# Staging of the relative-position-bias rows through DRAM: packed 32-wide layout and contiguous shifted window loads

A Trainium2 kernel in raw Bass, reviewed for correctness before it was run.

## The reference

~~~python
import jax, jax.numpy as jnp
from jax import lax
import numpy as np
D_MODEL = 1024
BATCH = 1
SEQ = 128
DEPTH = 1
DEC_BATCH = 1
DEC_SEQ = 512
PAST_LEN = 256
GRID_W = 64
D_ATTN = D_MODEL // 2
HEAD_DIM = 64
N_HEADS_A = D_ATTN // HEAD_DIM
WIN_ROWS = 8
WIN_COLS = 16
D_POOL = D_MODEL // 4
POOL_WINDOWS = (2, 4, 8, 16)
POOL_GROUP_DIM = D_POOL // len(POOL_WINDOWS)
D_CONV = D_MODEL // 4
CONV_WIDTH = 31
D_MIX = D_ATTN + D_POOL + D_CONV
D_IN = 3 * D_ATTN + D_POOL + 2 * D_CONV
N_EXPERTS = 16
N_GROUPS = 4
EXPERTS_PER_GROUP = N_EXPERTS // N_GROUPS
TOP_K = 2
D_FF = 512
EPS = 1e-6
kernel_name = "hybrid_natten_pool_conformer_moe_diffusion_step"
def rms_norm(x, g):
    xf = x.astype(jnp.float32)
    y = xf * lax.rsqrt(jnp.mean(xf * xf, axis=-1, keepdims=True) + EPS)
    return (y * g.astype(jnp.float32)).astype(x.dtype)
def ada_modulation(cond, w, b):
    m = jax.nn.silu(cond) @ w + b
    return jnp.split(m, 6, axis=-1)
def input_projection(h, w):
    B, L, _ = h.shape
    z = h @ w
    q = z[..., 0:D_ATTN].reshape(B, L, N_HEADS_A, HEAD_DIM)
    k = z[..., D_ATTN:2 * D_ATTN].reshape(B, L, N_HEADS_A, HEAD_DIM)
    v = z[..., 2 * D_ATTN:3 * D_ATTN].reshape(B, L, N_HEADS_A, HEAD_DIM)
    u_pool = z[..., 3 * D_ATTN:3 * D_ATTN + D_POOL]
    u_conv = z[..., 3 * D_ATTN + D_POOL:]
    return q, k, v, u_pool, u_conv
def context_attention(q, k, v):
    B, L = q.shape[:2]
    s = jnp.einsum('blhd,bmhd->bhlm', q, k).astype(jnp.float32) * (HEAD_DIM ** -0.5)
    p = jax.nn.softmax(s, axis=-1).astype(v.dtype)
    return jnp.einsum('bhlm,bmhd->blhd', p, v).reshape(B, L, D_ATTN)
def neighbourhood_attention(q, k, v, k_ctx, v_ctx, rpb):
    B, N, H, Dh = q.shape
    rows = N // GRID_W
    kr = min(WIN_ROWS, rows)
    r = np.arange(rows)
    rs = np.clip(r - kr // 2, 0, rows - kr)
    row_idx = rs[:, None] + np.arange(kr)[None, :]
    col = np.arange(GRID_W)
    cs = np.clip(col - WIN_COLS // 2, 0, GRID_W - WIN_COLS)
    col_mask = (col[None, :] >= cs[:, None]) & (col[None, :] < cs[:, None] + WIN_COLS)
    dr = row_idx - r[:, None] + (WIN_ROWS - 1)
    dc = np.clip(col[None, :] - col[:, None], -(WIN_COLS - 1), WIN_COLS - 1) + (WIN_COLS - 1)
    bias = rpb[:, dr[:, None, :, None], dc[None, :, None, :]]
    qg = q.reshape(B, rows, GRID_W, H, Dh)
    kg = k.reshape(B, rows, GRID_W, H, Dh)[:, row_idx]
    vg = v.reshape(B, rows, GRID_W, H, Dh)[:, row_idx]
    scale = HEAD_DIM ** -0.5
    s_loc = jnp.einsum('brchd,brjkhd->bhrcjk', qg, kg).astype(jnp.float32) * scale + bias.astype(jnp.float32)
    s_loc = jnp.where(col_mask[:, None, :], s_loc, -jnp.inf)
    s_ctx = jnp.einsum('brchd,bmhd->bhrcm', qg, k_ctx).astype(jnp.float32) * scale
    n_loc = kr * GRID_W
    s = jnp.concatenate([s_loc.reshape(B, H, rows, GRID_W, n_loc), s_ctx], axis=-1)
    p = jax.nn.softmax(s, axis=-1).astype(v.dtype)
    p_loc = p[..., :n_loc].reshape(B, H, rows, GRID_W, kr, GRID_W)
    p_ctx = p[..., n_loc:]
    out = (jnp.einsum('bhrcjk,brjkhd->brchd', p_loc, vg)
           + jnp.einsum('bhrcm,bmhd->brchd', p_ctx, v_ctx))
    return out.reshape(B, N, H * Dh)
def multiscale_pool(u, pool_w, pool_scale):
    B, L, C = u.shape
    uf = u.astype(jnp.float32)
    csum = jnp.concatenate([jnp.zeros((B, 1, C), jnp.float32), jnp.cumsum(uf, axis=1)], axis=1)
    t = np.arange(L)
    outs = []
    for g, w in enumerate(POOL_WINDOWS):
        lo = np.clip(t - w // 2, 0, L - 1)
        hi = np.clip(t + w - w // 2 - 1, 0, L - 1)
        cnt = (hi - lo + 1).astype(np.float32)
        sl = slice(g * POOL_GROUP_DIM, (g + 1) * POOL_GROUP_DIM)
        cg = csum[:, :, sl]
        mean = (cg[:, hi + 1] - cg[:, lo]) / jnp.asarray(cnt)[None, :, None]
        diff = (mean - uf[:, :, sl]).astype(u.dtype)
        outs.append(diff @ pool_w[g])
    return jnp.concatenate(outs, axis=-1) * pool_scale
def conformer_conv(u, conv_w, conv_b, ln_g, ln_b, pw_w, pw_b):
    a, g = jnp.split(u, 2, axis=-1)
    y = a * jax.nn.sigmoid(g)
    y = lax.conv_general_dilated(
        y, conv_w[:, None, :].astype(y.dtype), window_strides=(1,),
        padding=[(CONV_WIDTH // 2, CONV_WIDTH // 2)],
        dimension_numbers=('NWC', 'WIO', 'NWC'), feature_group_count=D_CONV) + conv_b
    yf = y.astype(jnp.float32)
    mu = jnp.mean(yf, axis=-1, keepdims=True)
    var = jnp.mean((yf - mu) ** 2, axis=-1, keepdims=True)
    yn = (yf - mu) * lax.rsqrt(var + EPS) * ln_g.astype(jnp.float32) + ln_b.astype(jnp.float32)
    yn = jax.nn.silu(yn).astype(u.dtype)
    return yn @ pw_w + pw_b
def mix_and_project(a, u_pool, u_conv, pool_w, pool_scale, conv_w, conv_b, ln_g, ln_b, pw_w, pw_b, w_out):
    m = jnp.concatenate([
        a,
        multiscale_pool(u_pool, pool_w, pool_scale),
        conformer_conv(u_conv, conv_w, conv_b, ln_g, ln_b, pw_w, pw_b)], axis=-1)
    return m @ w_out
def grouped_moe(h, w_router, b_router, w_gate, w_up, w_down):
    B, L, D = h.shape
    t = h.reshape(B * L, D)
    aff = jax.nn.sigmoid((t @ w_router).astype(jnp.float32))
    sel = aff + b_router.astype(jnp.float32)
    gscore = lax.top_k(sel.reshape(-1, N_GROUPS, EXPERTS_PER_GROUP), 2)[0].sum(-1)
    gbest = jnp.argmax(gscore, axis=-1)
    in_group = (jnp.arange(N_EXPERTS) // EXPERTS_PER_GROUP)[None, :] == gbest[:, None]
    _, idx = lax.top_k(jnp.where(in_group, sel, -jnp.inf), TOP_K)
    wsel = jnp.take_along_axis(aff, idx, axis=-1)
    wsel = wsel / jnp.sum(wsel, axis=-1, keepdims=True)
    gate = jnp.sum(jax.nn.one_hot(idx, N_EXPERTS, dtype=jnp.float32) * wsel[..., None], axis=1)
    hid = jax.nn.silu(jnp.einsum('td,edf->tef', t, w_gate)) * jnp.einsum('td,edf->tef', t, w_up)
    y = jnp.einsum('tef,efd->td', hid * gate[:, :, None].astype(hid.dtype), w_down)
    return y.reshape(B, L, D)
def setup_inputs(seed: int = 0) -> dict:
    key = jax.random.key(seed)
    ks = jax.random.split(key, 32)
    def nrm(k, shape, s):
        return jax.random.normal(k, shape, jnp.float32) * s
    return {
        "x_prompt": nrm(ks[0], (BATCH, SEQ, D_MODEL), 1.0),
        "x_sample": nrm(ks[1], (DEC_BATCH, DEC_SEQ, D_MODEL), 1.0),
        "cache_k": nrm(ks[2], (DEC_BATCH, DEPTH, PAST_LEN, N_HEADS_A, HEAD_DIM), 1.0),
        "cache_v": nrm(ks[3], (DEC_BATCH, DEPTH, PAST_LEN, N_HEADS_A, HEAD_DIM), 1.0),
        "c": nrm(ks[4], (DEC_BATCH, D_MODEL), 1.0),
        "c_ctx": nrm(ks[5], (D_MODEL,), 1.0),
        "w_ada": nrm(ks[6], (DEPTH, D_MODEL, 6 * D_MODEL), 0.5 * D_MODEL ** -0.5),
        "b_ada": nrm(ks[7], (DEPTH, 6 * D_MODEL), 0.02),
        "norm1_g": 1.0 + nrm(ks[8], (DEPTH, D_MODEL), 0.1),
        "norm2_g": 1.0 + nrm(ks[9], (DEPTH, D_MODEL), 0.1),
        "w_in": nrm(ks[10], (DEPTH, D_MODEL, D_IN), D_MODEL ** -0.5),
        "w_out": nrm(ks[11], (DEPTH, D_MIX, D_MODEL), D_MIX ** -0.5),
        "rpb": nrm(ks[12], (DEPTH, N_HEADS_A, 2 * WIN_ROWS - 1, 2 * WIN_COLS - 1), 0.1),
        "pool_w": nrm(ks[13], (DEPTH, len(POOL_WINDOWS), POOL_GROUP_DIM, POOL_GROUP_DIM), POOL_GROUP_DIM ** -0.5),
        "pool_scale": 1.0 + nrm(ks[14], (DEPTH, D_POOL), 0.1),
        "conv_w": nrm(ks[15], (DEPTH, CONV_WIDTH, D_CONV), CONV_WIDTH ** -0.5),
        "conv_b": nrm(ks[16], (DEPTH, D_CONV), 0.02),
        "conv_ln_g": 1.0 + nrm(ks[17], (DEPTH, D_CONV), 0.1),
        "conv_ln_b": nrm(ks[18], (DEPTH, D_CONV), 0.02),
        "conv_pw_w": nrm(ks[19], (DEPTH, D_CONV, D_CONV), D_CONV ** -0.5),
        "conv_pw_b": nrm(ks[20], (DEPTH, D_CONV), 0.02),
        "w_router": nrm(ks[21], (D_MODEL, N_EXPERTS), D_MODEL ** -0.5),
        "b_router": nrm(ks[22], (N_EXPERTS,), 0.01),
        "moe_w_gate": nrm(ks[23], (DEPTH, N_EXPERTS, D_MODEL, D_FF), D_MODEL ** -0.5),
        "moe_w_up": nrm(ks[24], (DEPTH, N_EXPERTS, D_MODEL, D_FF), D_MODEL ** -0.5),
        "moe_w_down": nrm(ks[25], (DEPTH, N_EXPERTS, D_FF, D_MODEL), D_FF ** -0.5),
        "final_g": 1.0 + nrm(ks[26], (D_MODEL,), 0.1),
    }
def reference(x_prompt, x_sample, cache_k, cache_v, c, c_ctx, w_ada, b_ada, norm1_g, norm2_g,
              w_in, w_out, rpb, pool_w, pool_scale, conv_w, conv_b, conv_ln_g, conv_ln_b,
              conv_pw_w, conv_pw_b, w_router, b_router, moe_w_gate, moe_w_up, moe_w_down, final_g):
    xp = x_prompt
    xs = x_sample
    new_k, new_v = [], []
    for l in range(DEPTH):
        sh1, sc1, g1, sh2, sc2, g2 = ada_modulation(c_ctx, w_ada[l], b_ada[l])
        h = rms_norm(xp, norm1_g[l]) * (1.0 + sc1) + sh1
        q, k, v, u_pool, u_conv = input_projection(h, w_in[l])
        a = context_attention(q, k, v)
        xp = xp + g1 * mix_and_project(a, u_pool, u_conv, pool_w[l], pool_scale[l], conv_w[l], conv_b[l],
                                       conv_ln_g[l], conv_ln_b[l], conv_pw_w[l], conv_pw_b[l], w_out[l])
        h2 = rms_norm(xp, norm2_g[l]) * (1.0 + sc2) + sh2
        xp = xp + g2 * grouped_moe(h2, w_router, b_router, moe_w_gate[l], moe_w_up[l], moe_w_down[l])
        new_k.append(k)
        new_v.append(v)
        sh1, sc1, g1, sh2, sc2, g2 = [m[:, None, :] for m in ada_modulation(c, w_ada[l], b_ada[l])]
        h = rms_norm(xs, norm1_g[l]) * (1.0 + sc1) + sh1
        q, k, v, u_pool, u_conv = input_projection(h, w_in[l])
        a = neighbourhood_attention(q, k, v, cache_k[:, l], cache_v[:, l], rpb[l])
        xs = xs + g1 * mix_and_project(a, u_pool, u_conv, pool_w[l], pool_scale[l], conv_w[l], conv_b[l],
                                       conv_ln_g[l], conv_ln_b[l], conv_pw_w[l], conv_pw_b[l], w_out[l])
        h2 = rms_norm(xs, norm2_g[l]) * (1.0 + sc2) + sh2
        xs = xs + g2 * grouped_moe(h2, w_router, b_router, moe_w_gate[l], moe_w_up[l], moe_w_down[l])
    y_prompt = rms_norm(xp, final_g)
    y_sample = rms_norm(xs, final_g)
    new_cache_k = jnp.stack(new_k, axis=1)
    new_cache_v = jnp.stack(new_v, axis=1)
    return (y_prompt, y_sample, new_cache_k, new_cache_v)
_drawn_inputs = setup_inputs
def setup_inputs(seed=0):
    import zlib
    import numpy as np
    out = dict(_drawn_inputs(seed))
    spreads = {}
    factors = {'cache_k': 3.01,
     'rpb': 8.0,
     'pool_scale': 2.688,
     'conv_b': 6.061,
     'conv_ln_g': 2.879,
     'conv_ln_b': 6.258,
     'conv_pw_b': 8.0}
    for name, (base, spread) in spreads.items():
        noise = np.random.default_rng([zlib.crc32(name.encode()), seed]).standard_normal(out[name].shape)
        drawn = base * np.exp(spread * noise) if base else spread * noise
        out[name] = __import__('jax').numpy.asarray(drawn.astype(out[name].dtype))
    for name, factor in factors.items():
        out[name] = (out[name] * factor).astype(out[name].dtype)
    return out
~~~

## The kernel before

This version passed the check below.

Parts that the change does not touch are left out, as marked.

~~~python
from contextlib import ExitStack
import numpy as np
import concourse.bass as bass
from concourse import mybir
from concourse.alu_op_type import AluOpType as ALU
ACT = mybir.ActivationFunctionType
F32 = mybir.dt.float32
U32 = mybir.dt.uint32
I32 = mybir.dt.int32
AX = mybir.AxisListType
P = 128
D = 1024
KD = D // P
NCTX = 128
NLAT = 512
NTOK = NLAT + NCTX
TT = NTOK // P
ROWS, COLS = 8, 64
G, GC = 8, 8
H, DH = 8, 64
DA = H * DH
PAST = 256
WR, WC = 8, 16
NE, NG, EPG = 16, 4, 4
DFF = 512
FC = DFF // P
TAPS = 31
HALO = TAPS // 2
EPS = 1e-6
NEG = -1e30
PADP = 8
LP = NLAT + 2 * PADP + NCTX + 2 * PADP
LC = NLAT + 2 * HALO + NCTX + 2 * HALO
CTXP = NLAT + 2 * PADP
CTXC = NLAT + 2 * HALO
NACC = LC - 2 * HALO
CAP = [P] * 6 + [96] * 6 + [64] * 4
VISIT = [0, 1, 12, 2, 6, 7, 13, 3, 8, 9, 14, 4, 10, 11, 5, 15]
# ... lines 39 to 44 left out
MAXOV = most_overflow()
MAXOV += MAXOV % 2
NT = NE + MAXOV + 2
BIG = NE + MAXOV
RING = 6
CW = [("ident", P), ("tri", P), ("ones", P), ("iota", P), ("tok", TT), ("tie", 16),
# ... lines 51 to 55 left out
CWID = _o
VR = [("c_ctx", 8), ("c", 8), ("norm1_g", 8), ("b_ada", 48)]
# ... lines 58 to 62 left out
NVEC = _o
# ... lines 64 to 67 left out
NCW = _o
def shape_constants():
# ... lines 70 to 90 left out
    put("thr", P * np.arange(8)[None, :])
    gq, qc = p // 64, p % 8
    k = np.arange(256)
    gk, kc = k // 64, k % 8
    m = np.zeros((P, 3, 256))
    for v, t in enumerate((0, 1, 3)):
        qcol = (2 * t + gq) * 8 + qc
        kcol = (2 * t - 1 + gk) * 8 + kc
        cs = np.clip(qcol - WC // 2, 0, COLS - WC)
# ... lines 100 to 103 left out
def fill_plan():
# ... lines 105 to 112 left out
    plan += [(("g", m), "A") for m in range(2)] + [(("gc",), "A"), (("adT", 4), "A"), (("ada", 5), "A")]
    plan += [(("q", m), "A") for m in range(4)] + [(("qc",), "A"), (("adT", 5), "A"), (("ada", 6), "A")]
    plan += [(("ck", i), "A") for i in range(2)]
    plan += [(("k", m), "A") for m in range(4)] + [(("kc",), "A"), (("adT", 6), "A"), (("ada", 7), "A")]
# ... lines 117 to 141 left out
LAG = 2
PAIRS = 4 * H
STEPS = PAIRS + 6
BESIDE = {1: ("pw", 0), 2: ("pw", 1), 3: ("pwc",), 4: ("ada", 9), 5: ("adT", 9), 7: ("ada", 10), 8: ("adT", 10),
          10: ("ada", 11), 11: ("adT", 11), 18: ("modT",), PAIRS: ("Sc", 0), PAIRS + 1: ("Sc", 1), PAIRS + 4: ("wo", 0, 0)}
PLAN = fill_plan()
NTH = {key: n for n, (key, _) in enumerate(PLAN)}
ASIDE = {("ada", 1): 6, ("adT", 1): 7, ("ada", 3): 6, ("adT", 3): 7}
BANK = {key: ASIDE.get(key, n % RING) for key, n in NTH.items()}
WHO = {key: who for key, who in PLAN}
TURN = {key: sum(1 for k, w in PLAN[:n + 1] if w == who) for n, (key, who) in enumerate(PLAN)}
LAST = {3: ("pac",), 4: ("gc",), 0: ("qc",), 1: ("kc",), 2: ("vc",)}
ORDER = [("ada", 0), ("ada", 2), ("in", 3), ("ada", 1), ("ada", 3), ("in", 4), ("ada", 4), ("ada", 5), ("in", 0),
         ("ada", 6), ("in", 1), ("in", 2), ("ada", 7), ("ada", 8), ("ada", 9), ("ada", 10), ("ada", 11), ("out", 0),
         ("out", 1)]
SLOT = [0, 1, 2, 0, 1, 0, 1, 2, 1, 0, 2, 1, 0, 2, 1, 0, 2, 1, 0]
LOADS = [(key, key if key[0] == "ada" else LAST[key[1]] if key[0] == "in" else ("wo", TT - 1, 1)) for key in ORDER]
LOADNO = {key: n for n, (key, _) in enumerate(LOADS)}
NLOAD = len(LOADS)
BEFORE = [max([p for p in range(n) if SLOT[p] == SLOT[n]], default=None) for n in range(NLOAD)]
EVEN = SLOT[-3:]
EVEN_BASE = [SLOT.count(s) for s in EVEN]
def build(nc, t):
    ctx = ExitStack()
    def sb(name, shape, dt=F32):
        return ctx.enter_context(nc.sbuf_tensor(name, shape, dt))
    def sem(name):
        return ctx.enter_context(nc.semaphore(name))
    bank = [ctx.enter_context(nc.psum_tensor(f"bank{i}", [P, 512], F32)) for i in range(8)]
# ... lines 171 to 199 left out
    bc = ra[:, 0:4096].rearrange("p (b n) -> p b n", b=4)
    cuts, o = [], 0
    for n in (4 * NTOK, 4 * 640, 4 * PAST, 4 * NCTX, 4 * 520, 520, 2 * 520, 512, H * 256, 1024, 2048, 1024):
        cuts.append(rb[:, o:o + n])
        o += n
    assert o <= 16984
    qT, kT, kcT, kpT = (v.rearrange("p (m n) -> p m n", m=4) for v in cuts[0:4])
    vl = cuts[4].rearrange("p (j h e) -> p j h e", j=4, h=H)
    vp = cuts[5].rearrange("p (h e) -> p h e", h=H)
    vc = cuts[6].rearrange("p (j h e) -> p j h e", j=2, h=H)
    at = cuts[7]
    raw = cuts[8].rearrange("p (h r w) -> p h r w", h=H, r=8)
    bm = cuts[9].rearrange("p (b n) -> p b n", b=4)
    pr = cuts[10].rearrange("p (b n) -> p b n", b=4)
    pts = cuts[11].rearrange("p (b n) -> p b n", b=2)
    hT0 = cuts[9].rearrange("p (k n) -> p k n", k=KD)
    ckr = cuts[10][:, 0:1024].rearrange("p (j n) -> p j n", j=2)
    odd = rb[:, 0:12288].rearrange("p (q n) -> p q n", q=3)
    bc2 = rb[:, 12288:14336].rearrange("p (b n) -> p b n", b=2)
# ... lines 219 to 233 left out
    mrow = re[0:64, 5312:5440]
    vrow, cwrow, rprow = re[:, 5000:5128], re[:, 5128:5256], re[:, 5256:5304]
    h2T = re[:, 0:5120].rearrange("p (k n) -> p k n", k=KD)
    xg = rc[:, 0:2048].rearrange("p (b n) -> p b n", b=2)
# ... lines 238 to 246 left out
    S = {n: sem(n) for n in """cst_in vec_in cw_in small_in poolw_in cachek_in cachev_in rpb_in rpad_out rwin_out raw_in bc_in bc2_in
# ... lines 248 to 252 left out
        first_ready x2_ready ssq3_ready ms3_ready sqrt3_ready rms3_ready xn3_ready out_ready last_ready out_done
        zeros_ready zeros_out moe_stored over_stored gi_seen xg_seen gi_ready dve_chain pool_chain act_chain""".split()}
    w_slot = [sem(f"w_slot{i}") for i in range(3)]
    w_odd = [sem(f"w_odd{i}") for i in range(3)]
# ... lines 257 to 273 left out
    def group(ap):
        return ap.rearrange("p (r g c) -> p g r c", r=ROWS, g=G)
    def ungroup(ap):
        return ap.rearrange("p (g r c) -> p g r c", r=ROWS, g=G)
    def ge(eng, s, n):
        if not (isinstance(n, int) and n <= 0):
# ... lines 280 to 310 left out
    def _(sp):
        sp.dma_start(cst[:, :], t["consts"]).then_inc(S["cst_in"], 16)
        for n, (key, _) in enumerate(LOADS):
            for i in range(TT) if n == 0 else ():
                if i < 4:
                    for g in range(2):
                        sp.dma_start(x[64 * g:64 * g + 64, i, :],
                                     t["x_sample"][0].rearrange("(r g c) d -> g r c d", r=ROWS, g=G)[2 * i + g]).then_inc(x_in[i], 16)
                else:
                    sp.dma_start(x[:, 4, :], t["x_prompt"][0]).then_inc(x_in[4], 16)
# ... lines 321 to 337 left out
            if n == 9:
                sp.wait_ge(S["zeros_ready"], 1)
                for q in range(NE, BIG):
                    sp.dma_start(t["yd"][q * P:(q + 1) * P, :], cuts[11]).then_inc(S["zeros_out"], 16)
                for q in range(NE):
                    if CAP[q] < P:
                        sp.dma_start(t["yd"][q * P + CAP[q]:(q + 1) * P, :], cuts[11][0:P - CAP[q], :]).then_inc(S["zeros_out"], 16)
            k, w = src.shape[1], src.shape[2]
            sp.dma_start(slots[:, SLOT[n], 0:k * w].rearrange("p (k n) -> p k n", k=k), src).then_inc(w_slot[SLOT[n]], 16)
# ... lines 347 to 419 left out
        for c in range(TT):
# ... lines 421 to 424 left out
            if c < 4:
                for g in range(2):
                    sp.dma_start(t["y_sample"][0].rearrange("(r g c) d -> g r c d", r=ROWS, g=G)[2 * c + g],
                                 fy[64 * g:64 * g + 64, c, 1, :]).then_inc(S["out_done"], 16)
            else:
# ... lines 430 to 432 left out
    def _(act):
# ... lines 434 to 490 left out
        for m in range(4):
            b = filled(act, "q", m)
            evac(qT[:, m, 0:NLAT], b[:, :], scale=DH ** -0.5)
        b = filled(act, "qc")
        evac(qT[:, :, NLAT:NTOK], b[:, :].rearrange("p (m n) -> p m n", m=4), scale=DH ** -0.5)
        adT(5)
# ... lines 497 to 647 left out
    def _(dve):
# ... lines 649 to 778 left out
        W = ra[:, 4736:5120]
# ... lines 780 to 814 left out
                                        float(k), in_g, ALU.is_equal, ALU.mult))
        link(v.tensor_tensor(sel2, hot[:, 0], hot[:, 1], ALU.add))
        v.memset(before[:, 0:NE], 0.0)
        link(v.tensor_copy(before[:, NE:2 * NE], sel2[:, 0:NE]))
        for c in range(1, TT):
            ins = v.tensor_tensor(before[:, (c + 1) * NE:(c + 2) * NE], before[:, c * NE:(c + 1) * NE],
                                  sel2[:, c * NE:(c + 1) * NE], ALU.add)
            if c < TT - 1:
                link(ins)
        ins.then_inc(S["route_ready"], 1)
        two = pa_[:, 64:64 + 2 * n]
        def pick(dst, vals):
            w = two.rearrange("p (k i e) -> p k i e", k=2, i=TT)
            link(v.tensor_tensor(w, hot.rearrange("p k (i e) -> p k i e", i=TT),
                                 vals.unsqueeze(1).to_broadcast([P, 2, TT, NE]), ALU.mult))
            link(v.tensor_reduce(dst, w, AX.X, ALU.add))
        q10 = pb_[:, 0:160].rearrange("p (q k i) -> p q k i", q=16, k=2)
        ex, rk, ofs, jt, row, til, ov, tt_, sl = (q10[:, q] for q in range(9))
        room = re[:, 4096:5120]
        no_later = room[:, 592:848].rearrange("p (e f) -> p e f", f=NE)
        link(v.tensor_tensor(no_later, K("iota")[:, 0:NE].unsqueeze(1).to_broadcast([P, NE, NE]),
                             K("iota")[:, 0:NE].unsqueeze(2).to_broadcast([P, NE, NE]), ALU.is_le))
        b = filled(dve, "rank")
        rank, rows = cnt, misc[:, 0:NE]
        v.tensor_copy(rows, b[:, 2 * n:2 * n + NE])
        link(v.tensor_copy(rank, b[:, 0:n]))
        v.tensor_tensor(rank, rank, b[:, n:2 * n], ALU.add).then_inc(S["evac_d"], 1)
        emptied(dve, "rank")
        tab = room[:, 0:48].rearrange("p (t e) -> p t e", t=3)
        base, capy, off = tab[:, 0], tab[:, 1], tab[:, 2]
        key, excess, nov, upto, small = (room[:, o:o + NE] for o in (48, 64, 80, 96, 112))
        pairs = room[:, 128:128 + 196].rearrange("p (a b) -> p a b", a=14)
        order, late = base[:, 2:NE], small[:, 2:NE]
        link(v.memset(small, 0.0))
        link(v.tensor_copy(base[:, 0:2], K("iota")[:, 0:2]))
        link(v.scalar_tensor_tensor(key, rows, float(NE), K("iota")[:, 0:NE], ALU.mult, ALU.subtract))
        link(v.tensor_tensor(pairs, key[:, 2:NE].unsqueeze(1).to_broadcast([P, 14, 14]),
                             key[:, 2:NE].unsqueeze(2).to_broadcast([P, 14, 14]), ALU.is_gt))
        link(v.tensor_reduce(order, pairs, AX.X, ALU.add))
        link(v.tensor_scalar(late, order, 4.0, -32.0, ALU.is_ge, ALU.mult))
        link(v.tensor_scalar(capy[:, 2:NE], order, 10.0, -32.0, ALU.is_ge, ALU.mult))
        link(v.tensor_tensor(capy[:, 2:NE], capy[:, 2:NE], late, ALU.add))
        link(v.memset(capy[:, 0:2], 0.0))
        link(v.tensor_scalar(capy, capy, float(P), None, ALU.add))
        link(v.tensor_scalar(order, order, 2.0, None, ALU.add))
        link(v.tensor_tensor(excess, rows, capy, ALU.subtract))
        over5 = room[:, 128:208].rearrange("p (e q) -> p e q", q=5)
        link(v.tensor_tensor(over5, excess.unsqueeze(2).to_broadcast([P, NE, 5]),
                             K("thr")[:, 0:5].unsqueeze(1).to_broadcast([P, NE, 5]), ALU.is_gt))
        link(v.tensor_reduce(nov, over5, AX.X, ALU.add))
        sums = room[:, 336:592].rearrange("p (e f) -> p e f", f=NE)
        link(v.tensor_tensor(sums, nov.unsqueeze(1).to_broadcast([P, NE, NE]),
                             no_later, ALU.mult))
        link(v.tensor_reduce(upto, sums, AX.X, ALU.add))
        link(v.tensor_tensor(off, upto, nov, ALU.subtract))
        pick(rk, three(rank))
        hits = room[:, 336:816].rearrange("p (t a e) -> p t a e", t=3, e=NE)
        link(v.tensor_tensor(hits, hot.rearrange("p k (i e) -> p (k i) e", e=NE).unsqueeze(1).to_broadcast([P, 3, 2 * TT, NE]),
                             tab.unsqueeze(2).to_broadcast([P, 3, 2 * TT, NE]), ALU.mult))
        of3 = room[:, 816:846].rearrange("p (t a) -> p t a", t=3)
        link(v.tensor_reduce(of3, hits, AX.X, ALU.add))
        bs, cp, ofs = (of3[:, q].rearrange("p (k i) -> p k i", k=2) for q in range(3))
        link(v.tensor_tensor(ov, rk, cp, ALU.subtract))
        over4 = room[:, 928:968].rearrange("p (a q) -> p a q", q=4)
        link(v.tensor_tensor(over4, ov.rearrange("p k i -> p (k i)").unsqueeze(2).to_broadcast([P, 2 * TT, 4]),
                             K("thr")[:, 1:5].unsqueeze(1).to_broadcast([P, 2 * TT, 4]), ALU.is_ge))
        link(v.tensor_reduce(jt.rearrange("p k i -> p (k i)"), over4, AX.X, ALU.add))
        link(v.tensor_scalar(ov, ov, 0.0, None, ALU.is_ge))
        link(v.scalar_tensor_tensor(sl, jt, float(P), cp, ALU.mult, ALU.add))
        link(v.tensor_tensor(sl, sl, ov, ALU.mult))
        link(v.tensor_tensor(row, rk, sl, ALU.subtract))
        link(v.tensor_tensor(tt_, ofs, jt, ALU.add))
        link(v.scalar_tensor_tensor(tt_, tt_, float(NE), bs, ALU.add, ALU.subtract))
        link(v.tensor_tensor(tt_, tt_, ov, ALU.mult))
        link(v.tensor_tensor(til, bs, tt_, ALU.add))
        link(v.scalar_tensor_tensor(sl, til, float(P), row, ALU.mult, ALU.add))
        link(v.tensor_copy(slot_u[:, :, :], sl))
        th = tilehot.rearrange("p (k c) n -> p k c n", k=2)
        link(v.tensor_tensor(th, K("iota")[:, 0:NT].unsqueeze(1).unsqueeze(1).to_broadcast([P, 2, TT, NT]),
                             til.unsqueeze(3).to_broadcast([P, 2, TT, NT]), ALU.is_equal))
        v.tensor_tensor(th, th, K("tok").unsqueeze(1).unsqueeze(3).to_broadcast([P, 2, TT, NT]),
                        ALU.mult).then_inc(S["tiles_hot"], 1)
        for k in range(2):
            v.tensor_tensor(rowhot[:, k * TT:(k + 1) * TT, :], K("iota").unsqueeze(1).to_broadcast([P, TT, P]),
                            row[:, k].unsqueeze(2).to_broadcast([P, TT, P]), ALU.is_equal).then_inc(S["rows_hot"], 1)
        b = filled(dve, "table")
        evac(ridx[:, :], b[:, 0:NT])
        names = room[:, 968:968 + 1 + MAXOV + 14]
        link(v.tensor_copy(names[:, 0:1], upto[:, 15:16]))
        tv = pa_[:, 64:64 + MAXOV * NE].rearrange("p (j e) -> p j e", j=MAXOV)
        jj = K("iota")[:, 0:MAXOV].unsqueeze(2).to_broadcast([P, MAXOV, NE])
        def row16(ap):
            return ap.unsqueeze(1).to_broadcast([P, MAXOV, NE])
        tu = W[:, 0:MAXOV * NE].rearrange("p (j e) -> p j e", j=MAXOV)
        link(v.tensor_tensor(tv, jj, row16(off), ALU.is_ge))
        link(v.tensor_tensor(tu, jj, row16(upto), ALU.is_lt))
        link(v.tensor_tensor(tv, tv, tu, ALU.mult))
        link(v.tensor_tensor(tv, tv, row16(K("iota")[:, 0:NE]), ALU.mult))
        link(v.tensor_reduce(names[:, 1:1 + MAXOV], tv, AX.X, ALU.add))
        link(v.tensor_tensor(pairs, K("iota")[:, 2:NE].unsqueeze(2).to_broadcast([P, 14, 14]),
                             base[:, 2:NE].unsqueeze(1).to_broadcast([P, 14, 14]), ALU.is_equal))
        link(v.tensor_tensor(pairs, pairs, K("iota")[:, 2:NE].unsqueeze(1).to_broadcast([P, 14, 14]), ALU.mult))
        link(v.tensor_reduce(names[:, 1 + MAXOV:], pairs, AX.X, ALU.add))
        v.tensor_copy(oi[:, 0:1 + MAXOV + 14], names).then_inc(S["oi_ready"], 1)
        pf = ra[:, 4096:4160].rearrange("p (b n) -> p b n", b=2)
        for k in range(2):
            link(v.tensor_tensor(tmp, aff, hot[:, k], ALU.mult))
            link(v.tensor_reduce(wts[:, k, :], three(tmp), AX.X, ALU.add))
        link(v.tensor_tensor(pf[:, 1, 0:TT], wts[:, 0, :], wts[:, 1, :], ALU.add))
        link(v.reciprocal(pf[:, 1, 8:8 + TT], pf[:, 1, 0:TT]))
        for k in range(2):
            link(v.tensor_tensor(wts[:, k, :], wts[:, k, :], pf[:, 1, 8:8 + TT], ALU.mult))
        def xt_out(i, b):
            c = cap(turn(i, b))
            dve.wait_ge(S["xt_full"], i * 4 + (2 * b + 2))
            ge(dve, "gu_full", i * 4 + (2 * b - 2))
            v.tensor_copy(xt[:, b, 4:8, 0:c],
                          bank[1][:, :].rearrange("p (k n) -> p k n", k=4)[:, :, 0:c]).then_inc(S["xt_evac_d"], 1)
        def tiles(i, b):
            c = cap(turn(i, b))
            dve.wait_ge(S["silu_done"], i * 2 + (b + 1))
            dve.wait_ge(S["gu_full"], i * 4 + (2 * b + 2))
            ge(dve, "hidT_full", i * 4 + (2 * b - 2))
            for cols in {P: (slice(0, 256), slice(256, 512)), 96: (slice(0, 256), slice(256, 384)),
                         64: (slice(0, 128), slice(128, 256))}[c]:
                v.tensor_tensor(hid[:, b, cols], gs[:, b, cols], bank[3][:, cols], ALU.mult).then_inc(S["hid_done"], 1)
            dve.wait_ge(S["hidT_full"], i * 4 + (2 * b + 2))
            ge(dve, "y_full", i * 4 + (2 * b - 2))
            a, w = {P: (256, 256), 96: (256, 128), 64: (128, 128)}[c]
            v.tensor_copy(hidT[:, b, a:a + w], bank[7][:, 0:w]).then_inc(S["hidT_evac_d"], 1)
            xt_out(i + b, 1 - b)
            dve.wait_ge(S["y_full"], i * 4 + (2 * b + 2))
            ge(dve, y_out[b], y_stored(i, b))
            a, w = (256, 256) if c == 64 else (512, 256 if c == 96 else 512)
            v.tensor_copy(yo[:, b, a:a + w], bank[5][:, 0:w]).then_inc(S["y_evac_d"], 1)
        xt_out(0, 0)
        over_tiles(dve, tiles)
        def mean_square(c):
            dve.wait_ge(S["ssq3_ready"], c + 1)
            v.tensor_scalar(ss[:, 0, c:c + 1], ss[:, 0, c:c + 1], 1.0 / D, EPS, ALU.mult, ALU.add).then_inc(S["ms3_ready"], 1)
        def inverse(c):
            dve.wait_ge(S["sqrt3_ready"], c + 1)
            v.reciprocal(ss[:, 2, c:c + 1], ss[:, 1, c:c + 1]).then_inc(S["rms3_ready"], 1)
        dve.wait_ge(S["bcend_in"], 16 * 3)
        for c in range(TT):
            dve.wait_ge(S["first_ready"], c + 1)
            link(v.scalar_tensor_tensor(fy[:, c, 0, :], fy[:, c, 1, :], wts[:, 1, c:c + 1], fy[:, c, 0, :],
                                        ALU.mult, ALU.add))
            if c >= 1:
                mean_square(c - 1)
            link(v.tensor_tensor(fy[:, c, 0, :], fy[:, c, 0, :], bc[:, 0 if c < 4 else 1, :], ALU.mult))
            if c >= 1:
                inverse(c - 1)
            v.tensor_tensor(x[:, c, :], x[:, c, :], fy[:, c, 0, :], ALU.add).then_inc(S["x2_ready"], 1)
        mean_square(TT - 1)
        inverse(TT - 1)
        dve.wait_ge(S["rms3_ready"], TT)
        v.scalar_tensor_tensor(fy[:, TT - 1, 1, :], x[:, TT - 1, :], ss[:, 2, TT - 1:TT], bc[:, 2, :],
                               ALU.mult, ALU.mult).then_inc(S["last_ready"], 1)
    @block.gpsimd
    def _(pool):
        link = chained(pool, "pool_chain")
        g = nc.gpsimd
        g.memset(cond[:, :, :], 0.0).then_inc(S["cond_zero"], 1)
        link(g.memset(rprow[0:120, :], 0.0))
        pool.dma_start(rprow[0:120, 8:8 + 31], t["rpb"][0].rearrange("h a b -> (h a) b")).then_inc(S["rpb_in"], 16)
        pool.dma_start(cwrow[0:2 * TAPS, :], t["conv_w"][0].rearrange("k (m p) -> (k m) p", p=P)).then_inc(S["cw_in"], 16)
        for name, rows in VR2:
            src = t[name]
            if len(src.shape) == 2:
                src = src[0]
            o = VO[name][0]
            pool.dma_start(cwrow[o:o + rows, :], src.rearrange("(a p) -> a p", p=P)).then_inc(S["cw_in"], 16)
        g.memset(poolw[:, :, :], 0.0).then_inc(S["rpad_ready"], 1)
        g.memset(vl[:, :, :, DH:DH + 1], 1.0)
        g.memset(vc[:, :, :, DH:DH + 1], 1.0)
        g.memset(vp[:, :, DH:DH + 1], 1.0).then_inc(S["ones_ready"], 1)
        g.memset(rc[:, 0:2 * LP], 0.0).then_inc(S["pads_ready"], 1)
        g.memset(cuts[11], 0.0).then_inc(S["zeros_ready"], 1)
        pool.wait_ge(S["rpad_ready"], 1)
        for q in range(4):
            a, m = 64 * (q % 2), q // 2
            pool.dma_start(poolw[a:a + 64, m, a:a + 64], t["pool_w"][0, q]).then_inc(S["poolw_in"], 16)
        pool.wait_ge(S["rpb_in"], 16)
        pool.dma_start(t["rpad"], rprow[0:120, :]).then_inc(S["rpad_out"], 16)
        filled(pool, "xT", TT - 1, 1)
        g.memset(re[:, 0:e0], 0.0).then_inc(S["pads_ready"], 1)
        def modulation(vec, a=0, n=KD):
            emptied(pool, "adT", 2 * vec + (a + n) // 4 - 1)
            m = mod[:, vec, :, a:a + n]
            def both(rows):
                return rows.unsqueeze(1).to_broadcast([P, 2, n])
            ins = g.tensor_tensor(m, m, both(V("b_ada")[:, 8 * vec + a:8 * vec + a + n]), ALU.add)
            if vec in (1, 4):
                link(ins)
                link(g.tensor_scalar(m, m, 1.0, None, ALU.add))
                ins = g.tensor_tensor(m, m, both(V("norm1_g" if vec == 1 else "norm2_g")[:, a:a + n]), ALU.mult)
            ins.then_inc(S["mod_ready"], 1)
        pool.wait_ge(S["evac_d"], 1)
        for a in (0, 4):
            modulation(0, a, 4)
            modulation(1, a, 4)
        pool.wait_ge(S["h_ready"], KD)
        g.tensor_copy(hT0[:, :, 0:64], hT[:, :, NLAT - 64:NLAT])
        g.tensor_copy(hT0[:, :, 64:128], hT[:, :, 0:64]).then_inc(S["h0_ready"], 1)
        pool.wait_ge(S["rpad_out"], 16)
        rp = t["rpad"].rearrange("(h a) w -> h a w", h=H)
        for qr in range(ROWS):
            pool.dma_start(t["rwin"][qr], rp[:, 7 - qr:15 - qr, :]).then_inc(S["rwin_out"], 16)
        pool.wait_ge(S["rwin_out"], 16 * ROWS)
        for gq in range(2):
            for qc in range(GC):
                a = 15 - 8 * gq - qc
                pool.dma_start(cuts[8][64 * gq + qc:64 * gq + 64:8, :].rearrange("p (n w) -> p n w", w=32),
                               t["rwin"].rearrange("q h a w -> q (h a) w")[:, :, a:a + 32]).then_inc(S["raw_in"], 16)
        emptied(pool, "pac")
        seg = ((PADP, 0, NLAT), (CTXP + PADP, NLAT, NCTX))
        def mean(src, m, half):
            p = slice(64 * half, 64 * half + 64)
            for a, b, w in seg:
                link(g.tensor_scalar(df[p, m, b:b + w], src[p, m, a:a + w], K("invw")[p, m:m + 1], None, ALU.mult))
        pool.wait_ge(S["cst_in"], 16)
        link(g.tensor_tensor(s1[:, :, 1:LP], up[:, :, 0:LP - 1], up[:, :, 1:LP], ALU.add))
        mean(s1, 0, 0)
        link(g.tensor_tensor(s2[:, :, 2:LP - 1], s1[:, :, 1:LP - 2], s1[:, :, 3:LP], ALU.add))
        mean(s2, 0, 1)
        link(g.tensor_tensor(s1[:, :, 4:LP - 3], s2[:, :, 2:LP - 5], s2[:, :, 6:LP - 1], ALU.add))
        mean(s1, 1, 0)
        link(g.tensor_tensor(s2[:, :, 8:LP - 7], s1[:, :, 4:LP - 11], s1[:, :, 12:LP - 3], ALU.add))
        mean(s2, 1, 1)
        edge = K("edge").rearrange("p (m s n) -> p m s n", m=2, s=2)
        for a, b, w in seg:
            link(g.tensor_tensor(df[:, :, b:b + 8], df[:, :, b:b + 8], edge[:, :, 0, :], ALU.mult))
            link(g.tensor_tensor(df[:, :, b + w - 8:b + w], df[:, :, b + w - 8:b + w], edge[:, :, 1, :], ALU.mult))
            ins = g.tensor_tensor(df[:, :, b:b + w], df[:, :, b:b + w], up[:, :, a:a + w], ALU.subtract)
        ins.then_inc(S["df_ready"], 1)
        modulation(2)
        modulation(3)
        emptied(pool, "vc")
        pool.dma_start(t["new_v"][0, 0], vp[:, :, 0:DH]).then_inc(S["vcache_out"], 16)
        emptied(pool, "ko")
        pool.dma_start(t["new_k"][0, 0].rearrange("n h e -> n (h e)"), at).then_inc(S["kcache_out"], 16)
        def row(vec, who):
            r = (2 * vec + who) * KD
            return t["modr"][r:r + KD, :].rearrange("a b -> (a b)").unsqueeze(0).to_broadcast([P, D])
        pool.wait_ge(S["raw_in"], 16 * 16)
        for s in range(PAIRS):
            if s >= 4:
                pool.wait_ge(S["smax_done"], s - 3)
            tile, h = s // H, s % H
            var = (0, 1, 1, 2)[tile]
            g.tensor_tensor(bm[:, s % 4, :].rearrange("p (g r c) -> p g r c", g=4, r=8),
                            raw[:, h, :, :].rearrange("p r (g c) -> p g r c", g=4),
                            K("mask")[:, 256 * var:256 * var + 256].rearrange("p (g r c) -> p g r c", g=4, r=8),
                            ALU.add).then_inc(S["bm_ready"], 1)
            if s == 11:
                modulation(4)
            if s == 16:
                modulation(5)
            if s == 22:
                emptied(pool, "modT")
                pool.dma_start(t["modr"], mrow).then_inc(S["mrow_out"], 16)
            if s == 25:
                pool.wait_ge(S["mrow_out"], 16)
                for q, (vec, who) in enumerate(((0, 1), (0, 0), (2, 1), (1, 1))):
                    pool.dma_start(bc[:, q, :], row(vec, who)).then_inc(S["bc_in"], 16)
        emptied(pool, "aT", 4)
        for q, vec in enumerate((2, 1)):
            pool.dma_start(bc2[:, q, :], row(vec, 0)).then_inc(S["bc2_in"], 16)
        for i in range(TT):
            if i < TT - 1:
                pool.wait_ge(S["hn_ready"], i + 1)
                g.tensor_tensor(h2[:, i % 2, :], h2[:, i % 2, :], bc[:, 3, :], ALU.add).then_inc(S["h2_ready"], 1)
                pool.wait_ge(S["h2_ready"], i + 1)
            else:
                pool.wait_ge(S["h2_last"], 1)
            pool.dma_start(t["h2d"][i * P:(i + 1) * P, :], h2[:, i % 2, :]).then_inc(h2_out[i % 2], 16)
        for q, src in enumerate((row(3, 1), row(3, 0), t["final_g"].rearrange("(a n) -> a n", a=1).to_broadcast([P, D]))):
            pool.dma_start(bc[:, q, :], src).then_inc(S["bcend_in"], 16)
        pool.wait_ge(h2_out[0], 16 * 3)
        pool.wait_ge(h2_out[1], 16 * 2)
        emptied(pool, "table")
        def gather(b, tile):
            c, at_n = P, bass.ds(tile, 1)
            if isinstance(tile, int):
                c, at_n = cap(tile), slice(place(tile), place(tile) + 1)
            g.tensor_copy(gi[:, b:b + 1], ridx[:, at_n]).then_inc(S["gi_ready"], 1)
            pool.wait_ge(S["gi_ready"], tile + 1)
            pool.sem_inc(S["gi_seen"], 1)
            g.indirect_dma_start(xg[0:c, b, :], None, t["h2d"],
                                 bass.IndirectOffsetOnAxis(ap=gi[0:c, b:b + 1], axis=0)).then_inc(xg_in[b], 16)
        gather(0, 0)
        gather(1, 1)
        def tiles(i, b):
            pool.wait_ge(S["xt_full"], i * 4 + (2 * b + 2))
            gather(b, i * 2 + (2 + b))
        def overflow(i, b):
            tiles(i, b)
            pool.wait_ge(xg_in[b], i * 16 + 32)
            pool.sem_inc(S["xg_seen"], 1)
        over_tiles(pool, tiles, overflow)
        for b in range(2):
            pool.wait_ge(xg_in[b], 16 * (NE // 2 + 1))
        pool.wait_ge(S["moe_stored"], 1)
        for c in range(TT):
            for k in range(2):
                g.indirect_dma_start(fy[:, c, k, :], None, t["yd"],
                                     bass.IndirectOffsetOnAxis(ap=slot_u[:, k, c:c + 1], axis=0)).then_inc(fy_in[c], 16)
        pool.wait_ge(S["bcend_in"], 48)
        for c in range(TT - 1):
            pool.wait_ge(S["xn3_ready"], c + 1)
            g.tensor_tensor(fy[:, c, 1, :], fy[:, c, 1, :], bc[:, 2, :], ALU.mult).then_inc(S["out_ready"], 1)
        pool.wait_ge(S["vcache_out"], 16)
    @block.tensor
    def _(pe):
        mm = nc.tensor.matmul
        def take(*key):
            n = NTH[key]
            if key in ASIDE:
                if key[1] == 3:
                    emptied(pe, key[0], 1)
            elif n >= RING:
                emptied(pe, *PLAN[n - RING][0])
            return bank[BANK[key]]
        def give(ins):
            ins.then_inc(S["psum_full"], 1)
        def slot(*key):
            n = LOADNO[key]
            pe.wait_ge(w_slot[SLOT[n]], 16 * SLOT[:n + 1].count(SLOT[n]))
            return slots[:, SLOT[n], :]
        def transposes(key, tiles):
            b = take(*key)
            for q, ap in enumerate(tiles):
                ins = nc.tensor.transpose(b[:, q * P:(q + 1) * P], ap, ident)
            give(ins)
        pe.wait_ge(S["vec_in"], 16 * len(VR))
        pe.wait_ge(S["cst_in"], 16)
        b = take("vec")
        give(nc.tensor.transpose(b[:, 0:NVEC], vrow[0:NVEC, :], ident[0:NVEC, 0:NVEC]))
        def ada(j):
            w = slot("ada", j).rearrange("p (k n) -> p k n", k=KD)
            if j == 0:
                pe.wait_ge(S["cond_ready"], 1)
            b = take("ada", j)
            for k in range(KD):
                for q in range(4):
                    ins = mm(b[32 * q:32 * q + 32, 0:P], cond[:, k, :], w[:, k, q * P:(q + 1) * P],
                             start=k == 0, stop=k == KD - 1)
            give(ins)
        def keep_warm(n):
            for _ in range(n):
                mm(bank[7][:, 0:P], ident, ident, start=True, stop=True)
        def adT(j):
            emptied(pe, "ada", j)
            b = take("adT", j)
            give(nc.tensor.transpose(b[:, 0:P], adr[:, :], ident))
        for i in range(TT):
            pe.wait_ge(S["xn_ready"], i + 1)
            for hf in range(2):
                transposes(("xT", i, hf), [xn[:, i % 2, (4 * hf + q) * P:(4 * hf + q + 1) * P] for q in range(4)])
        for j in (0, 2):
            ada(j)
            adT(j)
        pe.wait_ge(S["cw_in"], 16 * (len(VR2) + 1))
        b = take("cw")
        give(nc.tensor.transpose(b[:, 0:NCW], cwrow[0:NCW, :], ident[0:NCW, 0:NCW]))
        def project(load, latent, prompt, width=512, begun=0):
            w = slot("in", load)[:, 0:KD * width].rearrange("p (k n) -> p k n", k=KD)
            n = width // P
            for m in range(n):
                b = bank[BANK[latent, m]] if begun else take(latent, m)
                for k in range(begun, KD):
                    if begun and m == 0:
                        pe.wait_ge(S["h_ready"], k + 1)
                    ins = mm(b[:, :], w[:, k, m * P:(m + 1) * P], hT[:, k, 0:NLAT], start=k == 0, stop=k == KD - 1)
                give(ins)
            b = take(prompt)
            for m in range(n):
                for k in range(KD):
                    ins = mm(b[:, m * P:(m + 1) * P], w[:, k, m * P:(m + 1) * P], hT[:, k, NLAT:NTOK],
# ... lines 1195 to 1217 left out
        ada(5)
        project(0, "q", "qc")
        adT(5)
        ada(6)
# ... lines 1222 to 1485 left out
_INS = ["x_prompt", "x_sample", "cache_k", "cache_v", "c", "c_ctx", "w_ada", "b_ada", "norm1_g", "norm2_g", "w_in",
        "w_out", "rpb", "pool_w", "pool_scale", "conv_w", "conv_b", "conv_ln_g", "conv_ln_b", "conv_pw_w",
        "conv_pw_b", "w_router", "b_router", "moe_w_gate", "moe_w_up", "moe_w_down", "final_g"]
_OUTS = [("y_prompt", (1, NCTX, D)), ("y_sample", (1, NLAT, D)), ("new_k", (1, 1, NCTX, H, DH)),
         ("new_v", (1, 1, NCTX, H, DH))]
_SCRATCH = [("h2d", (NTOK, D)), ("yd", (BIG * P, D)), ("modr", (64, P)), ("rpad", (120, 48)), ("rwin", (8, H, 8, 48))]
def kernel(**inputs):
# ... lines 1493 to 1497 left out
    for name in _INS + ["consts"]:
        a = shape_constants() if name == "consts" else _np.ascontiguousarray(inputs[name])
        arrays[f"in_{name}"] = a
        t[name] = nc.dram_tensor(f"in_{name}", a.shape, F32, kind="ExternalInput").ap()
    for name, shape in _OUTS:
        t[name] = nc.dram_tensor(f"out_{name}", shape, F32, kind="ExternalOutput").ap()
    for name, shape in _SCRATCH:
        t[name] = nc.dram_tensor(f"scratch_{name}", shape, F32, kind="Internal").ap()
# ... lines 1506 to 1509 left out
~~~

## The change

The bias table is stored in rows of 32 floats instead of 48, and the eight row windows are packed back to back in the flat scratch tensor `rwin`, starting at element 8. Each shifted window load is then one contiguous 2048-float run per partition, `flat[a:a+16384]`, instead of 64 short strided runs. Columns that spill into a neighbouring row lie outside the attention window and get the large negative mask. The lead-in and the tail of the flat buffer are filled with zeros from `cuts[11]`.

~~~diff
--- before.py
+++ after.py
@@ -976,9 +976,9 @@
         link = chained(pool, "pool_chain")
         g = nc.gpsimd
         g.memset(cond[:, :, :], 0.0).then_inc(S["cond_zero"], 1)
         link(g.memset(rprow[0:120, :], 0.0))
-        pool.dma_start(rprow[0:120, 8:8 + 31], t["rpb"][0].rearrange("h a b -> (h a) b")).then_inc(S["rpb_in"], 16)
+        pool.dma_start(rprow[0:120, 0:31], t["rpb"][0].rearrange("h a b -> (h a) b")).then_inc(S["rpb_in"], 16)
         pool.dma_start(cwrow[0:2 * TAPS, :], t["conv_w"][0].rearrange("k (m p) -> (k m) p", p=P)).then_inc(S["cw_in"], 16)
         for name, rows in VR2:
             src = t[name]
             if len(src.shape) == 2:
@@ -1018,16 +1018,21 @@
         g.tensor_copy(hT0[:, :, 0:64], hT[:, :, NLAT - 64:NLAT])
         g.tensor_copy(hT0[:, :, 64:128], hT[:, :, 0:64]).then_inc(S["h0_ready"], 1)
         pool.wait_ge(S["rpad_out"], 16)
         rp = t["rpad"].rearrange("(h a) w -> h a w", h=H)
+        flat = t["rwin"].rearrange("q h a w -> (q h a w)")
+        pool.wait_ge(S["zeros_ready"], 1)
+        pool.dma_start(flat[0:8].unsqueeze(0), cuts[11][0:1, 0:8]).then_inc(S["rwin_out"], 16)
+        pool.dma_start(flat[16400:24576].rearrange("(a b) -> a b", a=8), cuts[11][0:8, 0:1022]).then_inc(S["rwin_out"], 16)
         for qr in range(ROWS):
-            pool.dma_start(t["rwin"][qr], rp[:, 7 - qr:15 - qr, :]).then_inc(S["rwin_out"], 16)
-        pool.wait_ge(S["rwin_out"], 16 * ROWS)
+            pool.dma_start(flat[8 + 2048 * qr:8 + 2048 * qr + 2048].rearrange("(h a w) -> h a w", h=H, a=8),
+                           rp[:, 7 - qr:15 - qr, 0:32]).then_inc(S["rwin_out"], 16)
+        pool.wait_ge(S["rwin_out"], 16 * (ROWS + 2))
         for gq in range(2):
             for qc in range(GC):
                 a = 15 - 8 * gq - qc
-                pool.dma_start(cuts[8][64 * gq + qc:64 * gq + 64:8, :].rearrange("p (n w) -> p n w", w=32),
-                               t["rwin"].rearrange("q h a w -> q (h a) w")[:, :, a:a + 32]).then_inc(S["raw_in"], 16)
+                pool.dma_start(cuts[8][64 * gq + qc:64 * gq + 64:8, :],
+                               flat[a:a + 16384].rearrange("(q n) -> q n", q=ROWS)).then_inc(S["raw_in"], 16)
         emptied(pool, "pac")
         seg = ((PADP, 0, NLAT), (CTXP + PADP, NLAT, NCTX))
         def mean(src, m, half):
             p = slice(64 * half, 64 * half + 64)
~~~

## The check

The check is the build for the chip, then a run in the instruction-level simulator with its race detector on. The run must end, and the outputs must be finite and agree with the reference within bounds. The ways it can end:

A. it passes
B. a data race: two accesses to the same memory (SBUF, PSUM or DRAM) that nothing orders, a PSUM bank conflict among them
C. a semaphore race: a wait that different increments can meet, or an increment or clear that is not ordered with a wait and can change what the wait sees
D. deadlock or hang: instructions wait on each other for ever, whether the build finds the cycle, the simulator stops, or the run times out
E. NaN or inf turns up in an output or on the way
F. wrong values: finite, but they differ from the reference by more than the check allows
G. a read of memory that was never written or still holds another tile's data, or an access out of bounds
H. the build refuses the kernel: no space, an operand or instruction that the hardware rules do not allow, or a check of the builder such as low-precision accumulation
I. the chip stops the program with an error

## The review, before the run

**Index map.** `rpad` column j now holds `rpb` column j, with zero at column 31. `flat[8 + 2048*qr + 32*(8h+r) + w]` holds `rpad[15h+7-qr+r, w]`. A load at shift `a = 15 - 8*gq - qc` gives `raw[..., w]` column j = w + a - 8 = w + 7 - 8gq - qc. This equals kcol - qcol + 15, the same as before. For j < 0 or j > 31 the load picks up a neighbouring row. Those keys are more than 15 columns away, so the mask covers them, and a finite value plus -1e30 is harmless.

**Shapes.**
- `rwin` has 8·8·8·48 = 24576 floats, and 24576 - 16400 = 8176 = 8·1022, so the tail fill is legal.
- The row-window DMAs are (8, 8, 32) on both sides.
- The raw loads are (8, 2048) on both sides, since `cuts[8]` is 2048 wide.
- No slice leaves its tensor.

**Semaphores.** `rwin_out` receives two fills plus eight windows, which is 160. The wait is `16 * (ROWS + 2)` = 160. `raw_in` still receives 16 DMAs against `16 * 16`. `zeros_ready` has one increment, and the new wait comes after the memset on the same queue, so no cycle appears.

**Ordering.**
- `rpb_in` still precedes the `rpad` store, and `rpad_out` precedes the window DMAs.
- The DRAM destinations are disjoint, so their concurrent writes do not race.
- The fills' reads of `cuts[11]` finish before the `rwin_out` wait passes.
- Attention's use of that buffer as `pts` depends on `bm_ready`, which Pool raises only after the `raw_in` wait. The new reads are therefore ordered before it.

**Coverage of the flat buffer (least trusted).** The writes are:
- `flat[0:8]`, zeros;
- `flat[8 + 2048*qr : 8 + 2048*qr + 2048]` for qr = 0..7, ending at 8 + 16384 = 16392;
- `flat[16400:24576]`, zeros.

Elements 16392 to 16399 are written by nobody. The reads are `flat[a:a + 16384]` with a from 0 to 15, so the largest shift reads through element 16398. Every shift above 8 enters the hole. Those shifts belong to gq = 0, qc = 0..6 (a = 15..9).

Only the last row, q = 7, is touched. Its run covers a + 14336 to a + 16383, so the bad positions are n ≥ 2056 - a. For a = 15 this is n = 2041..2047, meaning h = 7, r = 7, w = 25..31. For a = 9 only w = 31 is affected. In all, 7+6+5+4+3+2+1 = 28 floats land on partitions 56..62 of `raw`.

These positions are outside the window, but the mask cannot cancel them. The code forms `bm` with `raw ... K("mask") ... ALU.add`, an addition and not a select. Scratch that was never written reads as NaN in the simulator, and NaN plus -1e30 is NaN. For h = 7, `bm` is NaN at steps s = 7, 15, 23 and 31, once per query tile. It then enters scores, maximum and exponential, and from there the sample output.

The old code had no such hole. It wrote each `rwin[qr]` in full at width 48, and the largest column read was 15 + 31 = 46. Starting the tail fill at 16392 with width 1023 would cover the hole.

**Symptom.** The cause is a read of never-written DRAM. Such memory is filled with NaN, so the likely first report is a non-finite value on the way, at the copy or at the Pool add. An explicit uninitialised-read report is the close alternative.

Chances: A 3%, B 2%, C 1%, D 1%, E 54%, F 2%, G 35%, H 1%, I 1%.

Forecast: E

## The result

The version produced NaN or inf.

~~~text
NonfiniteError: scratch_rwin has 7 nan elements, 0.042724609375%
~~~

## The repair

A later version passed the same check. Against the failing version:

~~~diff
--- before.py
+++ after.py
@@ -1016,19 +1016,19 @@
             modulation(1, a, 4)
         pool.wait_ge(S["h_ready"], KD)
         g.tensor_copy(hT0[:, :, 0:64], hT[:, :, NLAT - 64:NLAT])
         g.tensor_copy(hT0[:, :, 64:128], hT[:, :, 0:64]).then_inc(S["h0_ready"], 1)
         pool.wait_ge(S["rpad_out"], 16)
         rp = t["rpad"].rearrange("(h a) w -> h a w", h=H)
         flat = t["rwin"].rearrange("q h a w -> (q h a w)")
         pool.wait_ge(S["zeros_ready"], 1)
         pool.dma_start(flat[0:8].unsqueeze(0), cuts[11][0:1, 0:8]).then_inc(S["rwin_out"], 16)
-        pool.dma_start(flat[16400:24576].rearrange("(a b) -> a b", a=8), cuts[11][0:8, 0:1022]).then_inc(S["rwin_out"], 16)
+        pool.dma_start(flat[8 + 16384:24576].rearrange("(a b) -> a b", a=8), cuts[11][0:8, 0:1023]).then_inc(S["rwin_out"], 16)
         for qr in range(ROWS):
             pool.dma_start(flat[8 + 2048 * qr:8 + 2048 * qr + 2048].rearrange("(h a w) -> h a w", h=H, a=8),
                            rp[:, 7 - qr:15 - qr, 0:32]).then_inc(S["rwin_out"], 16)
         pool.wait_ge(S["rwin_out"], 16 * (ROWS + 2))
         for gq in range(2):
             for qc in range(GC):
                 a = 15 - 8 * gq - qc
                 pool.dma_start(cuts[8][64 * gq + qc:64 * gq + 64:8, :],
                                flat[a:a + 16384].rearrange("(q n) -> q n", q=ROWS)).then_inc(S["raw_in"], 16)
~~~

## Why

The fault is that the writes to the flat scratch tensor leave a gap that the new loads read. Each row window is written at `flat[8 + 2048 * qr:8 + 2048 * qr + 2048]`. With qr from 0 to 7 these windows fill elements 8 to 16391. The head fill writes `flat[0:8]`, and the tail fill begins at `flat[16400:24576]`. No line shown writes elements 16392 to 16399.

The reader is `flat[a:a + 16384]` with `a = 15 - 8 * gq - qc`, so its last element is a + 16383. For a of 8 or less this is at most 16391 and the read is clean. For a from 9 to 15 the read runs past 16391, by a - 8 elements. The largest shift ends at 16398, still short of 16400. So the tail fill, as placed, covers no element that any of these sixteen loads reads. The elements that needed it are the ones just before it.

The tool's numbers fit exactly one load. The message reports 7 elements at 0.042724609375%, and 7 / 16384 = 0.00042724609375. The base is therefore 16384, the size of one load's source, and not the 24576 elements of the whole tensor. Seven elements in the gap means a - 8 = 7, so a = 15, which is gq = 0 and qc = 0. That is the first trip of the two loops and the first of the sixteen DMAs issued.

The order of events is then as follows. Pool passes `pool.wait_ge(S["rwin_out"], 16 * (ROWS + 2))`, because all ten writes have landed. It issues the load with a = 15. The check of that DMA's source finds NaN at elements 16392 to 16398, since the simulator fills never-written memory with NaN. The message names `scratch_rwin`, so the stop comes at the DRAM side of the copy, before any use of `raw`.

The semaphores have no part in this. The wait counts every write that exists. The missing write is simply not among them.

The repair changes one line. The tail fill becomes `flat[8 + 16384:24576]`, which starts at 16392, exactly where the last row window ends. Its length is 8184 = 8 · 1023, and the source `cuts[11][0:8, 0:1023]` still fits in a buffer 1024 wide. The DMA count is unchanged, so the wait value stays right.

This cures the fault and does more than quiet the checker. Every element a load can reach is now written before the wait passes, and the elements of the former gap hold zeros, which land at positions outside the attention window. The other parts of the first change are untouched by the repair and pass with it: the shift of `rprow` to column 0, the packed 32-wide windows, the head fill, the wait on `zeros_ready` and the contiguous loads.

The evidence does not settle what would have followed the load. That the NaN would pass through the Pool add into `bm` follows from the code, but was not run. The lines that carry `bm` on to the sample output are left out of the listing.

## On a chip

It may do harm, depending on what the seven scratch elements that the loads read hold. Ordinary finite leftovers should vanish under the -1e30 mask, but a NaN, an infinity or a very large leftover would survive the `ALU.add` and could spoil head 7 for at least some queries. This rests on the code alone; nothing shown says what an unwritten internal DRAM tensor holds on a chip.

## The review in hindsight

The review was right about both the cause and the letter. The deciding step was listing every write to the flat buffer by its end points and setting them against the last element of the largest load: "Elements 16392 to 16399 are written by nobody" beside "the largest shift reads through element 16398". Its count of seven bad floats for a = 15 is the number the tool printed.

The choice between E and G turned on noting that the simulator fills this never-written DRAM with NaN, so a non-finite value would be reported first. The review left open whether that would happen "at the copy or at the Pool add". The message shows it was the copy. No real flaw shows in the steps that bear on the result.

## What to carry to other kernels

When separate padded rows are packed into one flat buffer and read at shifting offsets, write down the half-open range of every write and check that each starts where the one before it ends. Then take the largest offset plus the run length and check that this end lies inside the written range. A fill that exists but starts a few elements late leaves memory that the simulator fills with NaN. An additive mask does not remove a NaN, so positions that are masked out still need a finite value, and one far smaller than the mask.
